# Pooling band products moved to split float32r operands in a table of their own, with a reordered tail of the last gate stream and of the output stores

A Trainium2 kernel in raw Bass, reviewed for correctness before it was run.

## The reference

~~~python
import math
import jax, jax.numpy as jnp
from jax import lax
import numpy as np
D_MODEL = 2048
BATCH = 1
SEQ = 512
DEPTH = 2
DEC_BATCH = 8
DEC_SEQ = 16
PAST_LEN = 128
CHUNK = 64
PLE_DIM = 256
POOL_W = 1024
POOL_WINDOWS = (2, 4, 8, 16)
POOL_GROUPS = len(POOL_WINDOWS)
POOL_GW = POOL_W // POOL_GROUPS
POOL_HIST = max(POOL_WINDOWS) - 1
RET_HEADS = 4
RET_DK = 256
RET_DV = 256
RET_W = RET_HEADS * RET_DV
MIX_W = POOL_W + RET_W
IN_W = 2 * POOL_W + 2 * RET_HEADS * RET_DK + 2 * RET_W
ROPE_BASE = 10000.0
EPS = 1e-6
GN_EPS = 1e-5
kernel_name = 'hymba_pool_retnet_streaming_step'
def rmsnorm(x, g):
    x32 = x.astype(jnp.float32)
    y = x32 * lax.rsqrt(jnp.mean(x32 * x32, axis=-1, keepdims=True) + EPS)
    return (y * g.astype(jnp.float32)).astype(x.dtype)
def rotary(x, pos):
    half = x.shape[-1] // 2
    inv = 1.0 / (ROPE_BASE ** (jnp.arange(half, dtype=jnp.float32) / half))
    ang = pos[:, None] * inv[None, :]
    cos = jnp.cos(ang)[None, :, None, :]
    sin = jnp.sin(ang)[None, :, None, :]
    x32 = x.astype(jnp.float32)
    x1, x2 = x32[..., :half], x32[..., half:]
    return jnp.concatenate([x1 * cos - x2 * sin, x1 * sin + x2 * cos], axis=-1)
def pool_mix(u, hist, offset, w_pool, pool_scale):
    B, L, _ = u.shape
    u32 = u.astype(jnp.float32)
    z = jnp.concatenate([hist.astype(jnp.float32), u32], axis=1)
    cs = jnp.concatenate([jnp.zeros((B, 1, POOL_W), jnp.float32),
                          jnp.cumsum(z, axis=1)], axis=1)
    pos = (offset + jnp.arange(L)).astype(jnp.float32)
    outs = []
    for g, w in enumerate(POOL_WINDOWS):
        sl = slice(g * POOL_GW, (g + 1) * POOL_GW)
        s = cs[:, POOL_HIST + 1:POOL_HIST + 1 + L, sl] - cs[:, POOL_HIST + 1 - w:POOL_HIST + 1 - w + L, sl]
        cnt = jnp.minimum(jnp.float32(w), pos + 1.0)
        outs.append(s / cnt[None, :, None])
    pooled = jnp.concatenate(outs, axis=-1) - u32
    pooled = pooled.reshape(B, L, POOL_GROUPS, POOL_GW)
    y = jnp.einsum('blgc,gcd->blgd', pooled, w_pool.astype(jnp.float32)).reshape(B, L, POOL_W)
    y = y * pool_scale.astype(jnp.float32)
    new_hist = z[:, -POOL_HIST:, :].astype(hist.dtype)
    return y, new_hist
def retention(q, k, v, S0):
    B, L, H, _ = q.shape
    C = min(CHUNK, L)
    nC = L // C
    lg = jnp.log(1.0 - 2.0 ** (-5.0 - jnp.arange(H, dtype=jnp.float32)))
    idx = jnp.arange(C, dtype=jnp.float32)
    diff = idx[:, None] - idx[None, :]
    D = jnp.where(diff[None] >= 0, jnp.exp(jnp.maximum(diff, 0.0)[None] * lg[:, None, None]), 0.0)
    q_decay = jnp.exp((idx[None, :] + 1.0) * lg[:, None])
    k_decay = jnp.exp((C - 1.0 - idx[None, :]) * lg[:, None])
    chunk_decay = jnp.exp(C * lg)
    def to_chunks(t):
        return t.reshape(B, nC, C, H, t.shape[-1]).transpose(1, 0, 3, 2, 4)
    qs, ks, vs = to_chunks(q), to_chunks(k), to_chunks(v.astype(jnp.float32))
    def step(S, inp):
        qc, kc, vc = inp
        scores = jnp.einsum('bhnd,bhmd->bhnm', qc, kc) * D[None]
        o_in = jnp.einsum('bhnm,bhmv->bhnv', scores, vc)
        o_x = jnp.einsum('bhnd,bhdv->bhnv', qc * q_decay[None, :, :, None], S)
        S_new = S * chunk_decay[None, :, None, None] + jnp.einsum(
            'bhmd,bhmv->bhdv', kc * k_decay[None, :, :, None], vc)
        return S_new, o_in + o_x
    S_fin, o = lax.scan(step, S0.astype(jnp.float32), (qs, ks, vs))
    o = o.transpose(1, 0, 3, 2, 4).reshape(B, L, H, RET_DV)
    return o, S_fin.astype(S0.dtype)
def layer(h, p_i, hist, S0, offset, g_mix, w_in, w_pool, pool_scale, g_gn, w_out, g_ple, w_pg, w_ple):
    B, L, _ = h.shape
    hn = rmsnorm(h, g_mix)
    z = hn @ w_in
    u, gp, q, k, v, gr = jnp.split(z, 6, axis=-1)
    y_pool, new_hist = pool_mix(u, hist, offset, w_pool, pool_scale)
    y_pool = y_pool * jax.nn.silu(gp.astype(jnp.float32))
    pos = (offset + jnp.arange(L)).astype(jnp.float32)
    qr = rotary(q.reshape(B, L, RET_HEADS, RET_DK), pos)
    kr = rotary(k.reshape(B, L, RET_HEADS, RET_DK), pos) * (RET_DK ** -0.5)
    o, S_new = retention(qr, kr, v.reshape(B, L, RET_HEADS, RET_DV), S0)
    mu = jnp.mean(o, axis=-1, keepdims=True)
    var = jnp.mean(jnp.square(o - mu), axis=-1, keepdims=True)
    o = ((o - mu) * lax.rsqrt(var + GN_EPS)).reshape(B, L, RET_W) * g_gn.astype(jnp.float32)
    o = o * jax.nn.silu(gr.astype(jnp.float32))
    mix = jnp.concatenate([y_pool, o], axis=-1).astype(h.dtype)
    h = h + mix @ w_out
    gate = jax.nn.sigmoid((rmsnorm(h, g_ple) @ w_pg).astype(jnp.float32))
    h = h + (gate * (p_i @ w_ple).astype(jnp.float32)).astype(h.dtype)
    return h, new_hist, S_new
def trunk(x, p, hist0, S0, offset, g_mix, w_in, w_pool, pool_scale, g_gn, w_out, g_ple, w_pg, w_ple, g_final):
    h = x
    hists, states = [], []
    for i in range(DEPTH):
        h, nh, ns = layer(h, p[i], hist0[i], S0[i], offset, g_mix[i], w_in[i], w_pool[i],
                          pool_scale[i], g_gn[i], w_out[i], g_ple[i], w_pg[i], w_ple[i])
        hists.append(nh)
        states.append(ns)
    return rmsnorm(h, g_final), jnp.stack(hists, axis=0), jnp.stack(states, axis=0)
def setup_inputs(seed: int = 0) -> dict:
    key = jax.random.key(seed)
    ks = jax.random.split(key, 20)
    f32 = jnp.float32
    nrm = lambda k, s, sc: jax.random.normal(k, s, f32) * sc
    return {
        'x_prompt': nrm(ks[0], (BATCH, SEQ, D_MODEL), 1.0),
        'x_sample': nrm(ks[1], (DEC_BATCH, DEC_SEQ, D_MODEL), 1.0),
        'p_prompt': nrm(ks[2], (DEPTH, BATCH, SEQ, PLE_DIM), 1.0),
        'p_sample': nrm(ks[3], (DEPTH, DEC_BATCH, DEC_SEQ, PLE_DIM), 1.0),
        'state_pool': nrm(ks[4], (DEPTH, DEC_BATCH, POOL_HIST, POOL_W), 1.0),
        'state_ret': nrm(ks[5], (DEPTH, DEC_BATCH, RET_HEADS, RET_DK, RET_DV), 0.1),
        'g_mix': 1.0 + nrm(ks[6], (DEPTH, D_MODEL), 0.02),
        'w_in': nrm(ks[7], (DEPTH, D_MODEL, IN_W), D_MODEL ** -0.5),
        'w_pool': nrm(ks[8], (DEPTH, POOL_GROUPS, POOL_GW, POOL_GW), POOL_GW ** -0.5),
        'pool_scale': 1.0 + nrm(ks[9], (DEPTH, POOL_W), 0.02),
        'g_gn': 1.0 + nrm(ks[10], (DEPTH, RET_W), 0.02),
        'w_out': nrm(ks[11], (DEPTH, MIX_W, D_MODEL), MIX_W ** -0.5),
        'g_ple': 1.0 + nrm(ks[12], (DEPTH, D_MODEL), 0.02),
        'w_pg': nrm(ks[13], (DEPTH, D_MODEL, D_MODEL), D_MODEL ** -0.5),
        'w_ple': nrm(ks[14], (DEPTH, PLE_DIM, D_MODEL), PLE_DIM ** -0.5),
        'g_final': 1.0 + nrm(ks[15], (D_MODEL,), 0.02),
    }
def reference(x_prompt, x_sample, p_prompt, p_sample, state_pool, state_ret, g_mix, w_in, w_pool,
              pool_scale, g_gn, w_out, g_ple, w_pg, w_ple, g_final):
    hist0 = jnp.zeros((DEPTH, BATCH, POOL_HIST, POOL_W), x_prompt.dtype)
    S0 = jnp.zeros((DEPTH, BATCH, RET_HEADS, RET_DK, RET_DV), x_prompt.dtype)
    y_prompt, new_pool_prompt, new_ret_prompt = trunk(
        x_prompt, p_prompt, hist0, S0, 0, g_mix, w_in, w_pool, pool_scale, g_gn, w_out,
        g_ple, w_pg, w_ple, g_final)
    y_sample, new_pool_sample, new_ret_sample = trunk(
        x_sample, p_sample, state_pool, state_ret, PAST_LEN, g_mix, w_in, w_pool, pool_scale,
        g_gn, w_out, g_ple, w_pg, w_ple, g_final)
    return (y_prompt, y_sample, new_pool_prompt, new_ret_prompt, new_pool_sample, new_ret_sample)
_drawn_inputs = setup_inputs
def setup_inputs(seed=0):
    import zlib
    import numpy as np
    out = dict(_drawn_inputs(seed))
    spreads = {}
    factors = {'pool_scale': 6.807, 'g_gn': 6.091, 'g_ple': 8.0, 'g_final': 2.746}
    for name, (base, spread) in spreads.items():
        noise = np.random.default_rng([zlib.crc32(name.encode()), seed]).standard_normal(out[name].shape)
        drawn = base * np.exp(spread * noise) if base else spread * noise
        out[name] = __import__('jax').numpy.asarray(drawn.astype(out[name].dtype))
    for name, factor in factors.items():
        out[name] = (out[name] * factor).astype(out[name].dtype)
    return out
~~~

## The kernel before

This version passed the check below.

Parts that the change does not touch are left out, as marked.

~~~python
from contextlib import ExitStack
import concourse.bass as bass
from concourse import mybir
F32 = mybir.dt.float32
F32R = mybir.dt.float32r
ALU = mybir.AluOpType
ACT = mybir.ActivationFunctionType
P = 128
D = 2048
DEPTH = 2
NT = 5
TOK = NT * P
NPT = 4
SB, SL = 8, 16
HEADS = 4
DH = 256
HIST = 15
WINDOWS = (2, 4, 8, 16)
PAST = 128
PLE = 256
NW = 512
KT = D // P
PAIRS = KT // 2
EPS, GN_EPS = 1e-6, 1e-5
G_HEAD = 3
G_OUT = D // NW
G_LAYER = HEADS * G_HEAD + 2 * G_OUT
M_LAYER = G_LAYER * PAIRS
T_UNITS = 20
H_UNITS = 30
PT_UNITS = 4
PLE_UNITS = 6
S_PRO = 0
S_HEAD = S_PRO + T_UNITS
S_OUT = S_HEAD + HEADS * H_UNITS
S_PG0 = S_OUT + T_UNITS + PT_UNITS
S_PG = S_PG0 + T_UNITS + PLE_UNITS
S_LAYER = S_PG + (G_OUT - 1) * PLE_UNITS
U_BAND, U_MAP, U_QT, U_KT, U_SC = 0, 3, 6, 9, 12
U_O = (14, 20, 22, 25)
U_D = (15, 21, 23, 26)
SQUARES = 2 * NT + 2 * NT + 3 * NT
FINISHED = (slice(0, 1024), slice(1024, D - NW))
H_ADDS = G_OUT - 1 + NT
U_DS = (16, 17, 18, 19, 24, 27, 28, 29)
STAGES = NT * (HEADS + 2 * G_OUT)
C_MASKP, C_MASKS, C_BAND0, C_BAND, C_PREV, C_BANDS, C_HISTS = (i * P for i in range(7))
C_D = 7 * P
C_D2 = C_D + NT
C_VP = C_D2 + NT
C_GP, C_GS = C_VP + 1, C_VP + 2
C_KS = C_GS + 1
C_HEAD = C_KS + 4
SPREAD = [0]
for _b in range(SB - 1):
    SPREAD.append(SPREAD[_b] + max(P - SL * (_b + 1), SL * (_b + 1)))
SPREAD_W = SPREAD[-1] + P
STACK = 3 * SL
STACK_BASE = 64
PC_MIX, PC_OUT, PC_PLE, PC_LAYER = 0, KT, 2 * KT, 3 * KT
PARAMS = (("g_mix", PC_MIX, KT), ("pool_scale", PC_OUT, KT // 2), ("g_gn", PC_OUT + KT // 2, KT // 2),
          ("g_ple", PC_PLE, KT))
K_PLAIN = tuple(range(KT))
K_OUT = (0, 1, 2, 3, 4, 5, 8, 9, 10, 11, 12, 13, 6, 7, 14, 15)
T_ORDER = {ks: [u for i in range(KT) for u in [(ks[i],)] + ([ks[i:i + 4]] if i % 4 == 0 else [])]
           for ks in (K_PLAIN, K_OUT)}
T_PROMPT = tuple(i + (i + 3) // 4 for i in range(KT))
T_SAMPLE = {i: i + i // 4 + 1 for i in range(0, KT, 4)}
T_FIRST = 3
def t_slot(s):
    return range(min(T_FIRST + 2 * s, T_UNITS), min(T_FIRST + 2 * s + 2, T_UNITS))
def build(nc, a):
    with ExitStack() as ctx:
        def sb(name, shape, dt=F32):
            return ctx.enter_context(nc.sbuf_tensor(name, shape, dt))
        def shared(first, second):
            with nc.sbuf_tensor(*first) as one_tensor:
                pass
            return one_tensor, sb(*second)
        def psum(name, shape):
            return ctx.enter_context(nc.psum_tensor(name, shape, F32))
        def sem(name):
            return ctx.enter_context(nc.semaphore(name))
        H = sb("H", [P, NT, D])
# ... lines 85 to 89 left out
        Z = sb("Z", [P, NT, NW])
        qT, pT_hi = shared(("qT", [P, 2, TOK], F32), ("pT_hi", [P, 2, TOK], F32R))
        kT, pT_lo = shared(("kT", [P, 2, TOK], F32), ("pT_lo", [P, 2, TOK], F32R))
        ST = sb("ST", [P, NT, P])
        Sp = sb("Sp", [P, 2, DH])
        vd = sb("vd", [P, 2, DH])
        P5, X = shared(("P5", [P, NT, PLE], F32), ("X", [P, 4, NW], F32R))
        qTm = sb("qTm", [P, 2, SPREAD_W])
        Ss = sb("Ss", [P, 4, 2, DH])
        head = sb("head", [P, C_HEAD])
        rope = sb("rope", [P, NT, DH])
        stage = sb("stage", [P, 2, NW])
        ident = sb("ident", [P, P])
        par = sb("par", [P, DEPTH * PC_LAYER])
        parl = sb("parl", [P, PC_LAYER])
        primer = sb("primer", [P, 1])
        ssq = sb("ssq", [P, NT, 2])
        ssq_last = sb("ssq_last", [P, NT, 3])
        ms = sb("ms", [P, NT])
        ms_last = sb("ms_last", [P, NT])
        rstd = sb("rstd", [P, NT])
        mhalf = sb("mhalf", [P, NT])
        st6 = sb("st6", [P, NT, 6])
        mv = sb("mv", [P, NT, 2])
        gv = sb("gv", [P, NT])
        gp = sb("gp", [P, NT])
        gr = sb("gr", [P, NT])
        tA, tB = ST[:, 0:2], ST[:, 2:4]
        pooledT, wpool, hist = kT, Sp, vd[:, 1]
        wple_hi, wple_lo = X[:, 0:2], X[:, 2:4]
        kv_hi, kv_lo = stage[:, 0].bitcast(F32R), stage[:, 1].bitcast(F32R)
        wple = Ss[:, 0:2].rearrange("p a b c -> p (a b c)").rearrange("p (k n) -> p k n", k=2)
        gfin_first = qTm[:].rearrange("p a n -> p (a n)")[:, 0:D - NW]
        gfin_last = Ss[:, 2].rearrange("p b c -> p (b c)")
        pstage = stage[:, 0, 0:P]
        acc = psum("acc", [P, NT, NW])
        side = psum("side", [P, 2, NW])
        osb = psum("osb", [P, NW])
        kv_parts = nc.dram_tensor("kv_parts", [P, 3, NW], F32, kind="Internal").ap()
        hres = nc.dram_tensor("h_residual", [TOK, D], F32, kind="Internal").ap()
# ... lines 130 to 140 left out
        t_high = sem("t_high")
        sq_done, ms_done, rstd_done, rstd_ok = sem("sq_done"), sem("ms_done"), sem("rstd_done"), sem("rstd_ok")
        rot_done = sem("rot_done")
        head_in = sem("head_in")
        upool_out = sem("upool_out")
        s_in = [sem(f"s_in{j}") for j in range(4)]
        s_out = [sem(f"s_out{j}") for j in range(4)]
        sp_out = sem("sp_out")
        qtm_in, vd_in = sem("qtm_in"), sem("vd_in")
        kv_split = sem("kv_split")
        kv_written, kv_stacked = sem("kv_written"), sem("kv_stacked")
        os_ready, os_free = sem("os_ready"), sem("os_free")
        gn_in, gn_pow = sem("gn_in"), sem("gn_pow")
        stage_free = sem("stage_free")
        hres_out, res_in = sem("hres_out"), sem("res_in")
        p_in, wple_in = sem("p_in"), sem("wple_in")
        p_high, wple_high, wple_low = sem("p_high"), sem("wple_high"), sem("wple_low")
        ch_rot, ch_gn, ch_gate, ch_ms = (sem(n) for n in ("ch_rot", "ch_gn", "ch_gate", "ch_ms"))
        gfin_in, gmul_done = sem("gfin_in"), sem("gmul_done")
# ... lines 160 to 181 left out
        def _(sp):
# ... lines 183 to 197 left out
                        for p in range(PAIRS):
                            src = view[one(l, 1), :, ks[2 * p]:ks[2 * p] + 2, one(g * NW, NW)]
                            sp.wait_ge(w_lo, m0 + p + 1)
                            for kk in range(2):
                                sp.dma_start(raw[:, p % 2, kk, :], src[:, :, kk].rearrange("l p c -> p (l c)")) \
                                    .then_inc(w_landed[p % 2], 16)
            for t in range(NT):
                dst = a["y_prompt"][0, t * P:(t + 1) * P, :] if t < NPT else \
                    a["y_sample"].rearrange("b s n -> (b s) n")
                for done, cols in ((y_first, slice(0, D - NW)), (y_last, slice(D - NW, D))):
                    sp.wait_ge(done, t + 1)
                    sp.dma_start(dst[:, cols], H[:, t, cols]).then_inc(y_out, 16)
            sp.wait_ge(y_out, 32 * NT)
        @block.gpsimd
        def _(po):
            po.wait_ge(const_in, 16 * (1 + len(PARAMS)))
            for c in range(1, 4):
                load_x(po, c)
            for t in range(NT):
                po.dma_start(rope[:, t], a["c_rope"][:, t]).then_inc(s_out[t] if t < 4 else sp_out, 16)
            po.memset(qTm[:], 0.0).then_inc(zeroed, 1)
            po.memset(mhalf[:], -0.5).then_inc(zeroed, 1)
# ... lines 220 to 224 left out
            with po.Fori(0, DEPTH) as l:
                for c in range(4):
                    po.wait_ge(x_in[c], 32)
                    po.wait_ge(h_upd, l * H_ADDS + (1 if c < 3 else 1 + NT))
                    settle(po)
                    cols = slice(c * NW, (c + 1) * NW)
                    po.dma_start(hres_v[:, :, cols], H[:, :, cols]).then_inc(hres_out, 16)
                rsqrt(l * 2 + 1)
                settle(po)
                with po.Fori(0, HEADS) as h:
                    hh = po.snap(l * HEADS + h)
                    s0 = po.snap(l * S_LAYER + h * H_UNITS + S_HEAD)
                    po.wait_ge(stage_free, l * STAGES + h * NT + 2)
                    settle(po)
                    po.dma_start(head[:], a["c_head"][one(h, 1)].rearrange("o p c -> p (o c)")).then_inc(head_in, 16)
                    po.wait_ge(sp_out, hh * 16 + 16)
                    settle(po)
                    po.dma_start(wpool[:], w_pool_v[one(l, 1), one(h, 1)].rearrange("l g p k c -> p (l g k) c")) \
                        .then_inc(head_in, 16)
                    po.dma_start(hist[0:SB * HIST, :], hist_v[one(l, 1), :, one(h * DH, DH)]
                                 .rearrange("l r c -> r (l c)")).then_inc(head_in, 16)
                    def load_state(b, n):
                        po.wait_ge(s_out[b % 4], (hh * 2 + n) * 16 + 16)
                        settle(po)
                        po.dma_start(Ss[:, b % 4], st_v[one(l, 1), b, one(h, 1)]
# ... lines 250 to 255 left out
                    for b in range(4):
                        load_state(b, 0)
                    po.wait_ge(acc_out, l * (G_LAYER * NT) + h * (G_HEAD * NT) + 2 * NT)
                    settle(po)
                    po.dma_start(a["new_pool_prompt"][one(l, 1), 0, :, one(h * DH, DH)].rearrange("l r c -> r (l c)"),
                                 Z[P - HIST:P, NPT - 1, 0:DH]).then_inc(upool_out, 16)
                    for b in range(SB):
                        po.dma_start(a["new_pool_sample"][one(l, 1), b, :, one(h * DH, DH)]
# ... lines 264 to 271 left out
                    po.dma_start(nsp_v[one(l, 1), 0, one(h, 1)].rearrange("l h p k c -> p (l h k) c"),
                                 Sp[:]).then_inc(sp_out, 16)
                    po.wait_ge(gn_in, hh + 1)
                    settle(po)
                    nc.gpsimd.tensor_tensor(gp[:], gv[:], mhalf[:], ALU.pow).then_inc(gn_pow, 1)
# ... lines 277 to 280 left out
                po.dma_start(P5[:, 0:NPT, :], a["p_prompt"][one(l, 1)].rearrange("l b (t p) c -> p (l b t) c", p=P)) \
                    .then_inc(p_in, 16)
                po.dma_start(P5[:, NPT, :], a["p_sample"][one(l, 1)].rearrange("l b s c -> (l b s) c")).then_inc(p_in, 16)
                po.wait_ge(hres_out, l * 64 + 64)
                settle(po)
                with po.Fori(0, G_OUT) as g:
                    po.wait_ge(stage_free, l * STAGES + g * NT + (HEADS * NT + 2))
                    settle(po)
                    po.dma_start(Z[:], hres_v[:, :, one(g * NW, NW)]).then_inc(res_in, 16)
                for j in range(4):
                    po.wait_ge(s_out[j], (l * HEADS + HEADS) * 32 + 16)
                settle(po)
                po.dma_start(wple, w_ple_v[one(l, 1), :, :, 0:NW].rearrange("l p k c -> p (l k) c")).then_inc(wple_in, 16)
                rsqrt(l * 2 + 2)
                with po.Fori(1, G_OUT) as g:
# ... lines 296 to 316 left out
        def _(ac):
# ... lines 318 to 331 left out
            def t_hi(s0, ks, units, col):
                for u in units:
# ... lines 334 to 343 left out
                    last.then_inc(t_high, 1)
            def stream(m0, jobs=lambda s: None, pairs=PAIRS):
                for s in range(KT):
                    if s % 2 == 0 and s // 2 < pairs:
# ... lines 348 to 358 left out
            def stage_slot(n0, t):
                ac.wait_ge(stage_free, n0 + t + (2 if t == 0 else 1))
                return stage[:, t % 2]
            def wait_acc(q, t):
# ... lines 363 to 366 left out
            def to_z(q):
                for t in range(NT):
                    wait_acc(q, t)
                    nc.scalar.activation(Z[:, t], acc[:, t], ACT.Copy, scale=rstd[:, t:t + 1]).then_inc(acc_out, 1)
            def to_stage_tile(q, n0, func, scaled, t):
                slot = stage_slot(n0, t)
                wait_acc(q, t)
                nc.scalar.activation(slot, acc[:, t], func, scale=rstd[:, t:t + 1] if scaled else 1.0) \
                    .then_inc(acc_out, 1)
            def to_stage(q, n0, func, scaled):
                for t in range(NT):
                    to_stage_tile(q, n0, func, scaled, t)
            with ac.Fori(0, DEPTH) as l:
# ... lines 380 to 386 left out
                def kv_and_gates(h, extra=lambda s: None):
                    hh, m0, q0, s0 = head_regs(h)
                    def spread_q(half):
                        for b in range(SB):
                            last = nc.scalar.activation(
                                qTm[:, half, SPREAD[b] + b * SL:SPREAD[b] + (b + 1) * SL],
                                qT[:, half, NPT * P + b * SL:NPT * P + (b + 1) * SL], ACT.Copy)
                        last.then_inc(qtm_in, 1)
                    def kv_jobs(s):
                        if s == 12:
                            ac.wait_ge(zeroed, 2)
                            ac.wait_ge(side_free, s0 + U_KT + 2)
                            spread_q(0)
                        if s == 14:
                            spread_q(1)
                    stream(m0 + PAIRS, kv_jobs)
                    ac.wait_ge(side_ready, s0 + U_KT)
                    ac.wait_ge(rot_done, hh * (2 * NT) + NT)
                    ac.wait_ge(upool_out, hh * (16 * (SB + 1)) + 16 * (SB + 1))
                    to_z(ac.snap(q0 + 1))
                    def decayed_chunk(c):
                        if c >= 2:
                            ac.wait_ge(side_ready, s0 + U_D[c - 2] + 1)
                        nc.scalar.activation(vd[:, c % 2], Z[:, c, DH:NW], ACT.Copy,
                                             scale=head[:, C_VP:C_VP + 1]).then_inc(vd_in, 1)
                    def split_kv():
                        ac.wait_ge(rot_done, hh * (2 * NT) + 2 * NT)
                        ac.wait_ge(stage_free, l * STAGES + h * NT + 2)
                        nc.scalar.activation(kv_hi[:, 0:DH], Z[:, NPT, 0:DH], ACT.Copy, scale=head[:, C_KS:C_KS + 1])
                        nc.scalar.activation(kv_hi[:, DH:NW], Z[:, NPT, DH:NW], ACT.Copy).then_inc(kv_split, 1)
                    def write_kv():
                        ac.wait_ge(kv_split, hh * 2 + 2)
                        ac.wait_ge(kv_stacked, hh * 32 + 32)
                        k, v = slice(0, DH), slice(DH, NW)
                        for dst, part, cols in ((slice(0, 2), 0, k), (slice(0, 3, 2), 0, v),
# ... lines 422 to 426 left out
                    def stack_kv():
                        ac.wait_ge(kv_written, hh * 64 + 64)
                        ac.wait_ge(side_ready, s0 + U_SC)
                        for i in range(2):
                            ac.dma_start(X[i * STACK_BASE:i * STACK_BASE + STACK].bitcast(F32),
                                         kv_parts[i * (P // 2):(i + 1) * (P // 2)]
                                         .rearrange("(b j) i c -> (j i) b c", j=SL)).then_inc(kv_stacked, 16)
                    def gate_jobs(s):
                        if s == 0:
                            ac.wait_ge(head_in, hh * 48 + 48)
                            ac.wait_ge(acc_out, q0 * NT + 3 * NT)
                        for c in {0: (0, 1), 8: (2,), 11: (3,)}.get(s, ()):
                            decayed_chunk(c)
                        if s in (3, 4, 6):
                            {3: split_kv, 4: write_kv, 6: stack_kv}[s]()
                        extra(s)
                    stream(m0 + 2 * PAIRS, gate_jobs)
                    to_stage(ac.snap(q0 + 2), ac.snap(l * STAGES + h * NT), ACT.Silu, True)
                m0 = ac.snap(l * M_LAYER)
# ... lines 446 to 450 left out
                def norm_jobs(s, base, n0):
                    if s == 4:
                        ac.wait_ge(stage_free, n0 + 2)
                    if s in (6, 8, 10, 12, 13):
                        squares(base, (6, 8, 10, 12, 13).index(s))
# ... lines 456 to 486 left out
                def split_wple(g, n):
                    ac.wait_ge(wple_in, l * (16 * G_OUT) + g * 16 + 16)
                    ac.wait_ge(side_ready, n)
                    nc.scalar.activation(wple_hi, wple, ACT.Copy).then_inc(wple_high, 1)
                def later_jobs(s, g):
                    if s == 0:
# ... lines 493 to 532 left out
        def _(ve):
# ... lines 534 to 573 left out
            def rotate(ch, t, off, q):
                if ch.n:
                    ve.wait_ge(rot_done, ch.base + ch.n)
                ve.wait_ge(acc_out, q * NT + t + NT + 1)
                z = Z[:, t, off:off + DH].rearrange("p (a b) -> p a b", a=2)
                cos = rope[:, t, 0:P].unsqueeze(1).to_broadcast([P, 2, P])
# ... lines 580 to 586 left out
            for _, col, n in PARAMS:
                nc.vector.tensor_copy(par[:].rearrange("p (l k) -> p l k", l=DEPTH)[:, :, col:col + n],
                                      side[:, 0, DEPTH * col:DEPTH * (col + n)].rearrange("p (l k) -> p l k", l=DEPTH)) \
                    .then_inc(par_c, 1)
            ve.wait_ge(par_c, len(PARAMS))
            with ve.Fori(0, DEPTH) as l:
                m0 = ve.snap(l * M_LAYER)
# ... lines 594 to 608 left out
                def kv_and_gates(h, extra=lambda s: None):
# ... lines 610 to 620 left out
                        return lambda bank: nc.vector.tensor_copy(
                            dst, bank[:, 0:dst.free_size()] if len(dst.shape) == 2 else
                            bank[:, 0:dst.free_size()].rearrange("p (a b) -> p a b", a=dst.shape[1]))
                    def store_map(tiles, bank):
                        dst = H[:, tiles[0]:tiles[0] + 2, one(h * DH, DH)] if len(tiles) > 1 else \
                            H[:, tiles[0], one(h * DH, DH)]
                        src = bank.rearrange("p (t c) -> p t c", t=2) if len(tiles) > 1 else bank[:, 0:DH]
                        return nc.vector.tensor_scalar(dst, src, 1.0, None, ALU.mult)
                    def kv_jobs(s):
                        for t in {0: (0, 1), 1: (2, 3), 2: (4,)}.get(s, ()):
                            rotate(rot, t, DH, q0)
                        if s == 2:
                            evac(U_BAND, copy(pooledT[:, 0, 0:NPT * P]))
                        if s == 3:
                            evac(U_BAND + 1, copy(pooledT[:, 1, 0:NPT * P]))
                        if s == 4:
                            evac(U_BAND + 2, copy(pooledT[:, :, NPT * P:TOK]))
                            ve.wait_ge(hres_out, l * 64 + 64)
                        if s == 6:
# ... lines 640 to 663 left out
                    def update(c):
                        if c == 0:
                            ve.wait_ge(sp_out, hh * 16 + 16)
                            evac(U_D[0], copy(Sp[:]))
                        else:
# ... lines 669 to 676 left out
                    def row_variance():
                        gn.wait()
                        gate(nc.vector.tensor_tensor(gv[:], mv[:, :, 1], head[:, C_D2:C_D2 + NT], ALU.mult))
                        gate.wait()
                        nc.vector.tensor_scalar(gv[:], gv[:], GN_EPS, None, ALU.add).then_inc(gn_in, 1)
                    def finish_norm():
                        ve.wait_ge(gn_pow, hh + 1)
                        gate(nc.vector.tensor_tensor(gr[:], gp[:], head[:, C_D:C_D + NT], ALU.mult))
                        gate.wait()
# ... lines 686 to 801 left out
                def pg_jobs(s):
# ... lines 803 to 807 left out
                    if s == 14:
                        mean_square(l, 1)
                def later_jobs(s, s1, g):
                    if s == 1:
                        split_wple(g)
# ... lines 813 to 826 left out
                for t in range(NT):
                    ve.wait_ge(acc_out, l * (G_LAYER * NT) + (G_LAYER * NT + t + 1))
                    nc.vector.tensor_tensor(Z[:, t], stage[:, t % 2], Z[:, t], ALU.mult).then_inc(stage_free, 1)
                    ve.wait_ge(stage_free, l * STAGES + (STAGES - NT + t + 1 + 2))
                    cols = H[:, t, D - NW:D]
                    nc.vector.tensor_tensor(cols, cols, Z[:, t], ALU.add).then_inc(h_upd, 1)
# ... lines 833 to 844 left out
            def finish_tile(t):
                ve.wait_ge(rstd_done, 2 * DEPTH + t + 1)
                cols = slice(D - NW, D)
                nc.vector.scalar_tensor_tensor(out=H[:, t, cols], in0=H[:, t, cols], scalar=rstd[:, t:t + 1],
                                               in1=gfin_last, op0=ALU.mult, op1=ALU.mult).then_inc(y_last, 1)
            for t in range(NT):
                mean_of_tile(t)
            for t in range(NT):
                finish_tile(t)
        @block.tensor
        def _(pe):
            pe.sem_inc(w_used, 2)
            pe.wait_ge(const_in, 16 * (1 + len(PARAMS)))
            n = DEPTH * PC_LAYER
            nc.tensor.transpose(side[:, 0, 0:n], pstage[0:n], ident[0:n, 0:n]).then_inc(par_t, 1)
            pe.wait_ge(par_c, len(PARAMS))
            def stream(q, ks=K_PLAIN, jobs=lambda s: None, t0=None, by_tiles=0):
                def tile(s, t):
                    k = ks[s]
                    p, kk = divmod(s, 2)
                    if s == 0:
                        pe.wait_ge(acc_out, q * NT + t + 1)
                    if t0 is not None and (t == 0 or t == NPT and s in T_SAMPLE):
                        pe.wait_ge(side_free, t0 + (T_PROMPT[s] if t == 0 else T_SAMPLE[s]) + 3)
                    tok = slice(t * P, (t + 1) * P)
                    nc.tensor.matmul(acc[:, t], Ahi[:, k, tok], Whi[:, p % 2, kk], start=(s == 0), stop=False)
                    nc.tensor.matmul(acc[:, t], Ahi[:, k, tok], Wlo[:, p % 2, kk], start=False, stop=False)
                    mm = nc.tensor.matmul(acc[:, t], Alo[:, k, tok], Whi[:, p % 2, kk], start=False,
                                          stop=(s == KT - 1))
                    if kk == 1 and t == NT - 1:
                        mm.then_inc(w_used, 1)
                    elif s == KT - 1:
                        mm.then_inc(acc_ready, 1)
                for s in range(KT - by_tiles):
                    if s % 2 == 0:
                        pe.wait_ge(w_lo, q * PAIRS + (s // 2 + 3))
                    for t in range(NT):
                        tile(s, t)
                    jobs(s)
                if by_tiles:
                    for s in range(KT - by_tiles, KT):
                        jobs(s)
                    pe.wait_ge(w_lo, q * PAIRS + PAIRS + 2)
                    for t in range(NT):
                        for s in range(KT - by_tiles, KT):
                            tile(s, t)
            def open_unit(s0, u):
                pe.wait_ge(side_free, s0 + u + 1)
                return side[:, u % 2]
            def turn_h(s0, ks, units):
                for u in units:
                    unit = T_ORDER[ks][u]
                    bank = open_unit(s0, u)
                    for j in range(4):
                        t, k = (j, unit[0]) if len(unit) == 1 else (NPT, unit[j])
                        last = nc.tensor.transpose(bank[:, j * P:(j + 1) * P], H[:, t, k * P:(k + 1) * P], ident[:])
                    last.then_inc(side_ready, 1)
            def mm(out, lhsT, rhs, start=True, stop=True):
                return nc.tensor.matmul(out, lhsT, rhs, start=start, stop=stop)
            with pe.Fori(0, DEPTH) as l:
# ... lines 905 to 908 left out
                def first_jobs(s):
                    for u in t_slot(s):
                        pe.wait_ge(x_in[T_ORDER[K_PLAIN][u][-1] // 4], 32)
                        if u == T_PROMPT[12]:
                            pe.wait_ge(h_upd, l * H_ADDS + 1 + NT)
                        turn_h(s0, K_PLAIN, (u,))
                stream(pe.snap(l * G_LAYER), jobs=first_jobs, t0=s0)
                def kv_and_gates(h, extra=lambda s: None):
                    hh = pe.snap(l * HEADS + h)
                    q0 = pe.snap(l * G_LAYER + h * G_HEAD)
                    s0 = pe.snap(l * S_LAYER + h * H_UNITS + S_HEAD)
                    z0 = pe.snap(hh * (2 * NT))
                    def band(c):
                        bank = open_unit(s0, U_BAND + c)
                        for j in range(NPT if c < 2 else 2):
                            t, ch = (j, c) if c < 2 else (NPT, j)
                            out = bank[:, j * P:(j + 1) * P]
                            cols = slice(ch * P, (ch + 1) * P)
                            if t == 0:
                                last = mm(out, Z[:, 0, cols], head[:, C_BAND0:C_BAND0 + P])
                            elif t < NPT:
                                mm(out, Z[:, t, cols], head[:, C_BAND:C_BAND + P], stop=False)
                                last = mm(out, Z[:, t - 1, cols], head[:, C_PREV:C_PREV + P], start=False)
                            else:
                                r = SB * HIST
                                mm(out, Z[:, t, cols], head[:, C_BANDS:C_BANDS + P], stop=False)
                                last = mm(out, hist[0:r, cols], head[0:r, C_HISTS:C_HISTS + P], start=False)
                        last.then_inc(side_ready, 1)
                    def pool_map(i):
                        bank = open_unit(s0, U_MAP + i)
                        for j, t in enumerate(((0, 1), (2, 3), (4,))[i]):
                            for c in range(2):
                                last = mm(bank[:, j * DH:(j + 1) * DH], pooledT[:, c, t * P:(t + 1) * P],
                                          wpool[:, c], start=(c == 0), stop=(c == 1))
                        last.then_inc(side_ready, 1)
                    def turn(u, i, off):
                        bank = open_unit(s0, u + i)
                        for j in range(NPT if i < 2 else 2):
                            t, half = (j, i) if i < 2 else (NPT, j)
                            last = nc.tensor.transpose(bank[:, j * P:(j + 1) * P],
                                                       Z[:, t, off + half * P:off + (half + 1) * P], ident[:])
                        last.then_inc(side_ready, 1)
                    def kv_jobs(s):
                        if s == 2:
                            pe.wait_ge(acc_out, q0 * NT + 2 * NT)
                            pe.wait_ge(head_in, hh * 48 + 48)
                            band(0)
                        if s == 3:
                            band(1)
                        if s == 4:
                            band(2)
                        if s == 6:
                            pe.wait_ge(side_free, s0 + U_MAP + 2)
                            pool_map(0)
                            pool_map(1)
# ... lines 964 to 986 left out
                    def update(c):
                        bank = open_unit(s0, U_D[c])
                        pe.wait_ge(vd_in, hh * NPT + c + 1)
                        for half in range(2):
                            last = mm(bank[:, half * DH:(half + 1) * DH], Z[:, c, half * P:(half + 1) * P],
                                      vd[:, c % 2])
                        last.then_inc(side_ready, 1)
                    def stream_output(b):
                        pe.wait_ge(s_in[b % 4], hh * 32 + 16 * (b // 4 + 1))
                        for half in range(2):
                            last = mm(osb[:, 0:DH], qTm[:, half, SPREAD[b]:SPREAD[b] + P], Ss[:, b % 4, half], start=False,
# ... lines 998 to 1000 left out
                    def stream_update(b):
                        bank = open_unit(s0, U_DS[b])
                        if b == 0:
                            pe.wait_ge(kv_stacked, hh * 32 + 64)
                        block_rows = slice(b // 4 * STACK_BASE, b // 4 * STACK_BASE + STACK)
                        kv = X[block_rows, b % 4]
# ... lines 1007 to 1061 left out
                def out_jobs(s):
                    for u in t_slot(s):
                        if T_ORDER[K_OUT][u][0] == K_OUT[12] and len(T_ORDER[K_OUT][u]) == 1:
                            pe.wait_ge(stage_free, l * STAGES + (HEADS * NT + 2))
                        turn_h(s_out0, K_OUT, (u,))
                    if s == 12:
# ... lines 1068 to 1079 left out
                def next_turns(s):
                    if s == 12:
                        pe.wait_ge(stage_free, l * STAGES + ((HEADS + G_OUT - 1) * NT + 2))
                    turn_h(s0, K_PLAIN, {12: (0,), 13: (1,), 14: (2,)}.get(s, ()))
                stream(pe.snap(q0 + (G_OUT - 1)), K_OUT, next_turns)
                q0 = pe.snap(l * G_LAYER + HEADS * G_HEAD + G_OUT)
                def ple(s1, u0, i):
                    bank = open_unit(s1, u0 + i)
                    t = min(i, NPT)
# ... lines 1089 to 1096 left out
                def pg_jobs(s):
                    for u in t_slot(s):
                        if u == T_PROMPT[12]:
                            pe.wait_ge(stage_free, l * STAGES + ((HEADS + G_OUT) * NT + 2))
                        turn_h(s0, K_PLAIN, (u,))
                    if s == 9:
# ... lines 1103 to 1105 left out
                stream(q0, jobs=pg_jobs, t0=s0)
                def later_jobs(s, s1, g):
                    if s == 3:
                        pe.wait_ge(wple_low, l * G_OUT + g + 1)
                    if s % 2 and 3 <= s <= 13:
                        ple(s1, 0, s // 2 - 1)
                with pe.Fori(1, G_OUT - 1) as g:
                    s1 = pe.snap(l * S_LAYER + g * PLE_UNITS + (S_PG - PLE_UNITS))
                    stream(pe.snap(q0 + g), jobs=lambda s: later_jobs(s, s1, g))
                s1 = pe.snap(l * S_LAYER + S_LAYER - PLE_UNITS)
                stream(pe.snap(q0 + (G_OUT - 1)), jobs=lambda s: later_jobs(s, s1, G_OUT - 1), by_tiles=4)
_INS = ["x_prompt", "x_sample", "p_prompt", "p_sample", "state_pool", "state_ret", "g_mix", "w_in", "w_pool",
        "pool_scale", "g_gn", "w_out", "g_ple", "w_pg", "w_ple", "g_final"]
_OUTS = [("y_prompt", (1, 512, D)), ("y_sample", (SB, SL, D)),
         ("new_pool_prompt", (DEPTH, 1, HIST, HEADS * DH)), ("new_ret_prompt", (DEPTH, 1, HEADS, DH, DH)),
         ("new_pool_sample", (DEPTH, SB, HIST, HEADS * DH)), ("new_ret_sample", (DEPTH, SB, HEADS, DH, DH))]
def _tables():
    import numpy as np
    n = np.arange(P)
    pos = np.concatenate([np.arange(NPT * P), PAST + np.arange(P) % SL]).astype(np.float32)
    half = DH // 2
    inv = np.float32(1.0) / (np.float32(10000.0) ** (np.arange(half, dtype=np.float32) / np.float32(half)))
    ang = (pos[:, None] * inv[None, :].astype(np.float32)).astype(np.float32).astype(np.float64)
    rope = np.concatenate([np.cos(ang), np.sin(ang)], axis=1).reshape(NT, P, DH).transpose(1, 0, 2)
    head = np.zeros((HEADS, P, C_HEAD))
    b, i = n // SL, n % SL
    same = b[:, None] == b[None, :]
    key_scale = DH ** -0.5
    for h in range(HEADS):
        g = 1.0 - 2.0 ** (-5.0 - h)
        t = head[h]
        t[:, C_MASKP:C_MASKP + P] = (n[:, None] <= n[None, :]) * g ** -(n[:, None] + 1.0) * key_scale
        t[:, C_MASKS:C_MASKS + P] = (same & (i[:, None] <= i[None, :])) * g ** -(i[:, None] + 1.0) * key_scale
        t[:, C_D:C_D + NPT] = (g ** (n + 1.0))[:, None]
        t[:, C_D + NPT] = g ** (i + 1.0)
        t[:, C_D2:C_D2 + NT] = t[:, C_D:C_D + NT] ** 2
        t[:, C_VP] = g ** (P - 1.0 - n) * key_scale
        t[:, C_GP], t[:, C_GS] = g ** P, g ** SL
        t[:, C_KS] = g ** (SL - 1.0 - i) * key_scale
        w = WINDOWS[h]
        inside = (n[:, None] <= n[None, :]) & (n[:, None] > n[None, :] - w)
        eye = np.eye(P)
        t[:, C_BAND0:C_BAND0 + P] = inside / np.minimum(w, n + 1.0)[None, :] - eye
        t[:, C_BAND:C_BAND + P] = inside / w - eye
        t[:, C_PREV:C_PREV + P] = (n[:, None] - P > n[None, :] - w) / w
        t[:, C_BANDS:C_BANDS + P] = (same & inside) / w - eye
        r = np.arange(SB * HIST)
        t[0:SB * HIST, C_HISTS:C_HISTS + P] = ((r // HIST)[:, None] == b[None, :]) & \
            ((r % HIST - HIST)[:, None] > i[None, :] - w)
        t[0:SB * HIST, C_HISTS:C_HISTS + P] /= w
    return {"c_ident": np.eye(P, dtype=np.float32), "c_rope": rope.astype(np.float32),
            "c_head": head.astype(np.float32)}
def kernel(**inputs):
    import numpy as _np
    import concourse.bacc as _bacc
    from concourse import mybir as _mybir
    from concourse.bass_utils import run_bass_kernel_spmd as _run
    nc = _bacc.Bacc("TRN2", target_bir_lowering=False, num_devices=1)
    arrays, a = {}, {}
    for name, value in [(n, inputs[n]) for n in _INS] + list(_tables().items()):
        value = _np.ascontiguousarray(value)
        arrays[f"in_{name}"] = value
        a[name] = nc.dram_tensor(f"in_{name}", value.shape, _mybir.dt.from_np(value.dtype), kind="ExternalInput").ap()
    for name, shape in _OUTS:
        a[name] = nc.dram_tensor(f"out_{name}", shape, F32, kind="ExternalOutput").ap()
# ... lines 1171 to 1174 left out
~~~

## The change

The pooling band products run as float32r matmuls instead of fp32. The inputs `u` and the pool history are split into high and low float32r parts, and the band matrices become a separate float32r table whose only inexact band is itself split in two. The parts live in memory that is idle at that point (`X`, `pT_hi`, the first half of `stage`), so SBUF grows by only about 512 bytes per partition. In the last gate stream of a layer, TensorE works on the second-last weight pair for tiles 0 and 1 while the last pair is still being split, and the final stores send the last columns first.

~~~diff
--- before.py
+++ after.py
@@ -43,15 +43,17 @@
 FINISHED = (slice(0, 1024), slice(1024, D - NW))
 H_ADDS = G_OUT - 1 + NT
 U_DS = (16, 17, 18, 19, 24, 27, 28, 29)
 STAGES = NT * (HEADS + 2 * G_OUT)
-C_MASKP, C_MASKS, C_BAND0, C_BAND, C_PREV, C_BANDS, C_HISTS = (i * P for i in range(7))
-C_D = 7 * P
+C_MASKP, C_MASKS = 0, P
+C_D = 2 * P
 C_D2 = C_D + NT
 C_VP = C_D2 + NT
 C_GP, C_GS = C_VP + 1, C_VP + 2
 C_KS = C_GS + 1
 C_HEAD = C_KS + 4
+B_FIRST, B_FIRST_LO, B_TILE, B_PREV, B_SAMPLE, B_HIST = range(6)
+C_BANDS = 6 * P
 SPREAD = [0]
 for _b in range(SB - 1):
     SPREAD.append(SPREAD[_b] + max(P - SL * (_b + 1), SL * (_b + 1)))
 SPREAD_W = SPREAD[-1] + P
@@ -97,9 +99,10 @@
         qTm = sb("qTm", [P, 2, SPREAD_W])
         Ss = sb("Ss", [P, 4, 2, DH])
         head = sb("head", [P, C_HEAD])
         rope = sb("rope", [P, NT, DH])
-        stage = sb("stage", [P, 2, NW])
+        bands = sb("bands", [P, C_BANDS], F32R)
+        hist_parts, stage = shared(("hist_parts", [P, 2, DH], F32R), ("stage", [P, 2, NW], F32))
         ident = sb("ident", [P, P])
         par = sb("par", [P, DEPTH * PC_LAYER])
         parl = sb("parl", [P, PC_LAYER])
         primer = sb("primer", [P, 1])
@@ -115,8 +118,10 @@
         gp = sb("gp", [P, NT])
         gr = sb("gr", [P, NT])
         tA, tB = ST[:, 0:2], ST[:, 2:4]
         pooledT, wpool, hist = kT, Sp, vd[:, 1]
+        u_hi = X[:].rearrange("p a b -> p (a b)")[:, 0:NT * DH].rearrange("p (t c) -> p t c", t=NT)
+        u_lo = pT_hi[:].rearrange("p a b -> p (a b)").rearrange("p (t c) -> p t c", t=NT)
         wple_hi, wple_lo = X[:, 0:2], X[:, 2:4]
         kv_hi, kv_lo = stage[:, 0].bitcast(F32R), stage[:, 1].bitcast(F32R)
         wple = Ss[:, 0:2].rearrange("p a b c -> p (a b c)").rearrange("p (k n) -> p k n", k=2)
         gfin_first = qTm[:].rearrange("p a n -> p (a n)")[:, 0:D - NW]
@@ -146,8 +151,9 @@
         s_in = [sem(f"s_in{j}") for j in range(4)]
         s_out = [sem(f"s_out{j}") for j in range(4)]
         sp_out = sem("sp_out")
         qtm_in, vd_in = sem("qtm_in"), sem("vd_in")
+        u_high, u_low = sem("u_high"), sem("u_low")
         kv_split = sem("kv_split")
         kv_written, kv_stacked = sem("kv_written"), sem("kv_stacked")
         os_ready, os_free = sem("os_ready"), sem("os_free")
         gn_in, gn_pow = sem("gn_in"), sem("gn_pow")
@@ -203,9 +209,9 @@
                                     .then_inc(w_landed[p % 2], 16)
             for t in range(NT):
                 dst = a["y_prompt"][0, t * P:(t + 1) * P, :] if t < NPT else \
                     a["y_sample"].rearrange("b s n -> (b s) n")
-                for done, cols in ((y_first, slice(0, D - NW)), (y_last, slice(D - NW, D))):
+                for done, cols in ((y_last, slice(D - NW, D)), (y_first, slice(0, D - NW))):
                     sp.wait_ge(done, t + 1)
                     sp.dma_start(dst[:, cols], H[:, t, cols]).then_inc(y_out, 16)
             sp.wait_ge(y_out, 32 * NT)
         @block.gpsimd
@@ -236,8 +242,10 @@
                     s0 = po.snap(l * S_LAYER + h * H_UNITS + S_HEAD)
                     po.wait_ge(stage_free, l * STAGES + h * NT + 2)
                     settle(po)
                     po.dma_start(head[:], a["c_head"][one(h, 1)].rearrange("o p c -> p (o c)")).then_inc(head_in, 16)
+                    po.dma_start(bands[:], a["c_bands"][one(h, 1)].rearrange("o p c -> p (o c)").bitcast(F32R)) \
+                        .then_inc(head_in, 16)
                     po.wait_ge(sp_out, hh * 16 + 16)
                     settle(po)
                     po.dma_start(wpool[:], w_pool_v[one(l, 1), one(h, 1)].rearrange("l g p k c -> p (l g k) c")) \
                         .then_inc(head_in, 16)
@@ -392,8 +400,16 @@
                                 qTm[:, half, SPREAD[b] + b * SL:SPREAD[b] + (b + 1) * SL],
                                 qT[:, half, NPT * P + b * SL:NPT * P + (b + 1) * SL], ACT.Copy)
                         last.then_inc(qtm_in, 1)
                     def kv_jobs(s):
+                        if s == 0:
+                            ac.wait_ge(acc_out, q0 * NT + 2 * NT)
+                            nc.scalar.activation(u_hi, Z[:, :, 0:DH], ACT.Copy).then_inc(u_high, 1)
+                        if s == 1:
+                            ac.wait_ge(head_in, hh * 64 + 64)
+                            ac.wait_ge(stage_free, l * STAGES + h * NT + 2)
+                            nc.scalar.activation(hist_parts[0:SB * HIST, 0], hist[0:SB * HIST], ACT.Copy) \
+                                .then_inc(u_high, 1)
                         if s == 12:
                             ac.wait_ge(zeroed, 2)
                             ac.wait_ge(side_free, s0 + U_KT + 2)
                             spread_q(0)
@@ -432,9 +448,9 @@
                                          kv_parts[i * (P // 2):(i + 1) * (P // 2)]
                                          .rearrange("(b j) i c -> (j i) b c", j=SL)).then_inc(kv_stacked, 16)
                     def gate_jobs(s):
                         if s == 0:
-                            ac.wait_ge(head_in, hh * 48 + 48)
+                            ac.wait_ge(head_in, hh * 64 + 64)
                             ac.wait_ge(acc_out, q0 * NT + 3 * NT)
                         for c in {0: (0, 1), 8: (2,), 11: (3,)}.get(s, ()):
                             decayed_chunk(c)
                         if s in (3, 4, 6):
@@ -626,8 +642,17 @@
                             H[:, tiles[0], one(h * DH, DH)]
                         src = bank.rearrange("p (t c) -> p t c", t=2) if len(tiles) > 1 else bank[:, 0:DH]
                         return nc.vector.tensor_scalar(dst, src, 1.0, None, ALU.mult)
                     def kv_jobs(s):
+                        if s == 0:
+                            ve.wait_ge(u_high, hh * 2 + 1)
+                            nc.vector.tensor_tensor(u_lo, Z[:, :, 0:DH], u_hi.bitcast(F32), ALU.subtract) \
+                                .then_inc(u_low, 1)
+                        if s == 1:
+                            ve.wait_ge(u_high, hh * 2 + 2)
+                            r = slice(0, SB * HIST)
+                            nc.vector.tensor_tensor(hist_parts[r, 1], hist[r], hist_parts[r, 0].bitcast(F32),
+                                                    ALU.subtract).then_inc(u_low, 1)
                         for t in {0: (0, 1), 1: (2, 3), 2: (4,)}.get(s, ()):
                             rotate(rot, t, DH, q0)
                         if s == 2:
                             evac(U_BAND, copy(pooledT[:, 0, 0:NPT * P]))
@@ -857,9 +882,9 @@
             pe.wait_ge(const_in, 16 * (1 + len(PARAMS)))
             n = DEPTH * PC_LAYER
             nc.tensor.transpose(side[:, 0, 0:n], pstage[0:n], ident[0:n, 0:n]).then_inc(par_t, 1)
             pe.wait_ge(par_c, len(PARAMS))
-            def stream(q, ks=K_PLAIN, jobs=lambda s: None, t0=None, by_tiles=0):
+            def stream(q, ks=K_PLAIN, jobs=lambda s: None, t0=None, by_tiles=False):
                 def tile(s, t):
                     k = ks[s]
                     p, kk = divmod(s, 2)
                     if s == 0:
@@ -874,20 +899,23 @@
                     if kk == 1 and t == NT - 1:
                         mm.then_inc(w_used, 1)
                     elif s == KT - 1:
                         mm.then_inc(acc_ready, 1)
-                for s in range(KT - by_tiles):
+                for s in range(KT - (4 if by_tiles else 0)):
                     if s % 2 == 0:
                         pe.wait_ge(w_lo, q * PAIRS + (s // 2 + 3))
                     for t in range(NT):
                         tile(s, t)
                     jobs(s)
                 if by_tiles:
-                    for s in range(KT - by_tiles, KT):
+                    for s in range(KT - 4, KT):
                         jobs(s)
+                    for t in (0, 1):
+                        tile(KT - 4, t)
+                        tile(KT - 3, t)
                     pe.wait_ge(w_lo, q * PAIRS + PAIRS + 2)
                     for t in range(NT):
-                        for s in range(KT - by_tiles, KT):
+                        for s in range(KT - (2 if t < 2 else 4), KT):
                             tile(s, t)
             def open_unit(s0, u):
                 pe.wait_ge(side_free, s0 + u + 1)
                 return side[:, u % 2]
@@ -924,16 +952,19 @@
                             t, ch = (j, c) if c < 2 else (NPT, j)
                             out = bank[:, j * P:(j + 1) * P]
                             cols = slice(ch * P, (ch + 1) * P)
                             if t == 0:
-                                last = mm(out, Z[:, 0, cols], head[:, C_BAND0:C_BAND0 + P])
+                                products = ((u_hi[:, 0], B_FIRST), (u_hi[:, 0], B_FIRST_LO), (u_lo[:, 0], B_FIRST))
                             elif t < NPT:
-                                mm(out, Z[:, t, cols], head[:, C_BAND:C_BAND + P], stop=False)
-                                last = mm(out, Z[:, t - 1, cols], head[:, C_PREV:C_PREV + P], start=False)
+                                products = ((u_hi[:, t], B_TILE), (u_lo[:, t], B_TILE),
+                                            (u_hi[:, t - 1], B_PREV), (u_lo[:, t - 1], B_PREV))
                             else:
-                                r = SB * HIST
-                                mm(out, Z[:, t, cols], head[:, C_BANDS:C_BANDS + P], stop=False)
-                                last = mm(out, hist[0:r, cols], head[0:r, C_HISTS:C_HISTS + P], start=False)
+                                products = ((u_hi[:, t], B_SAMPLE), (u_lo[:, t], B_SAMPLE),
+                                            (hist_parts[0:SB * HIST, 0], B_HIST), (hist_parts[0:SB * HIST, 1], B_HIST))
+                            for i, (rows, band_of) in enumerate(products):
+                                n = rows.shape[0]
+                                last = mm(out, rows[:, cols], bands[0:n, band_of * P:(band_of + 1) * P],
+                                          start=(i == 0), stop=(i == len(products) - 1))
                         last.then_inc(side_ready, 1)
                     def pool_map(i):
                         bank = open_unit(s0, U_MAP + i)
                         for j, t in enumerate(((0, 1), (2, 3), (4,))[i]):
@@ -950,9 +981,10 @@
                         last.then_inc(side_ready, 1)
                     def kv_jobs(s):
                         if s == 2:
                             pe.wait_ge(acc_out, q0 * NT + 2 * NT)
-                            pe.wait_ge(head_in, hh * 48 + 48)
+                            pe.wait_ge(head_in, hh * 64 + 64)
+                            pe.wait_ge(u_low, hh * 2 + 2)
                             band(0)
                         if s == 3:
                             band(1)
                         if s == 4:
@@ -1112,9 +1144,9 @@
                 with pe.Fori(1, G_OUT - 1) as g:
                     s1 = pe.snap(l * S_LAYER + g * PLE_UNITS + (S_PG - PLE_UNITS))
                     stream(pe.snap(q0 + g), jobs=lambda s: later_jobs(s, s1, g))
                 s1 = pe.snap(l * S_LAYER + S_LAYER - PLE_UNITS)
-                stream(pe.snap(q0 + (G_OUT - 1)), jobs=lambda s: later_jobs(s, s1, G_OUT - 1), by_tiles=4)
+                stream(pe.snap(q0 + (G_OUT - 1)), jobs=lambda s: later_jobs(s, s1, G_OUT - 1), by_tiles=True)
 _INS = ["x_prompt", "x_sample", "p_prompt", "p_sample", "state_pool", "state_ret", "g_mix", "w_in", "w_pool",
         "pool_scale", "g_gn", "w_out", "g_ple", "w_pg", "w_ple", "g_final"]
 _OUTS = [("y_prompt", (1, 512, D)), ("y_sample", (SB, SL, D)),
          ("new_pool_prompt", (DEPTH, 1, HIST, HEADS * DH)), ("new_ret_prompt", (DEPTH, 1, HEADS, DH, DH)),
@@ -1127,8 +1159,9 @@
     inv = np.float32(1.0) / (np.float32(10000.0) ** (np.arange(half, dtype=np.float32) / np.float32(half)))
     ang = (pos[:, None] * inv[None, :].astype(np.float32)).astype(np.float32).astype(np.float64)
     rope = np.concatenate([np.cos(ang), np.sin(ang)], axis=1).reshape(NT, P, DH).transpose(1, 0, 2)
     head = np.zeros((HEADS, P, C_HEAD))
+    bands = np.zeros((HEADS, P, C_BANDS))
     b, i = n // SL, n % SL
     same = b[:, None] == b[None, :]
     key_scale = DH ** -0.5
     for h in range(HEADS):
@@ -1144,18 +1177,18 @@
         t[:, C_KS] = g ** (SL - 1.0 - i) * key_scale
         w = WINDOWS[h]
         inside = (n[:, None] <= n[None, :]) & (n[:, None] > n[None, :] - w)
         eye = np.eye(P)
-        t[:, C_BAND0:C_BAND0 + P] = inside / np.minimum(w, n + 1.0)[None, :] - eye
-        t[:, C_BAND:C_BAND + P] = inside / w - eye
-        t[:, C_PREV:C_PREV + P] = (n[:, None] - P > n[None, :] - w) / w
-        t[:, C_BANDS:C_BANDS + P] = (same & inside) / w - eye
+        first = (inside / np.minimum(w, n + 1.0)[None, :] - eye).astype(np.float32)
+        high = (first.view(np.uint32) & np.uint32(0xFFFFF000)).view(np.float32)
         r = np.arange(SB * HIST)
-        t[0:SB * HIST, C_HISTS:C_HISTS + P] = ((r // HIST)[:, None] == b[None, :]) & \
-            ((r % HIST - HIST)[:, None] > i[None, :] - w)
-        t[0:SB * HIST, C_HISTS:C_HISTS + P] /= w
+        from_hist = np.zeros((P, P))
+        from_hist[0:SB * HIST] = (((r // HIST)[:, None] == b[None, :]) &
+                                  ((r % HIST - HIST)[:, None] > i[None, :] - w)) / w
+        bands[h] = np.stack([high, first - high, inside / w - eye, (n[:, None] - P > n[None, :] - w) / w,
+                             (same & inside) / w - eye, from_hist], axis=1).reshape(P, C_BANDS)
     return {"c_ident": np.eye(P, dtype=np.float32), "c_rope": rope.astype(np.float32),
-            "c_head": head.astype(np.float32)}
+            "c_head": head.astype(np.float32), "c_bands": bands.astype(np.float32)}
 def kernel(**inputs):
     import numpy as _np
     import concourse.bacc as _bacc
     from concourse import mybir as _mybir
~~~

## The check

The check is the build for the chip, then a run in the instruction-level simulator with its race detector on. The run must end, and the outputs must be finite and agree with the reference within bounds. The ways it can end:

A. it passes
B. a data race: two accesses to the same memory (SBUF, PSUM or DRAM) that nothing orders, a PSUM bank conflict among them
C. a semaphore race: a wait that different increments can meet, or an increment or clear that is not ordered with a wait and can change what the wait sees
D. deadlock or hang: instructions wait on each other for ever, whether the build finds the cycle, the simulator stops, or the run times out
E. NaN or inf turns up in an output or on the way
F. wrong values: finite, but they differ from the reference by more than the check allows
G. a read of memory that was never written or still holds another tile's data, or an access out of bounds
H. the build refuses the kernel: no space, an operand or instruction that the hardware rules do not allow, or a check of the builder such as low-precision accumulation
I. the chip stops the program with an error

## The review, before the run

**Weight pairs in the `by_tiles` tail (least trust).** The regular loop takes pair s//2 only after `pe.wait_ge(w_lo, q * PAIRS + (s // 2 + 3))`. The offset follows from a starting value of 2, which agrees with `sp.wait_ge(w_lo, m0 + p + 1)` before a raw slot is reloaded.
- The shortened loop ends at s = 11, so its last wait is at s = 10, for `q * PAIRS + 8`. That covers pairs 0 to 5.
- The new code then runs `tile(KT - 4, t)` and `tile(KT - 3, t)` for t = 0 and 1. These read `Whi[:, 0]` and `Wlo[:, 0]` as pair 6, which needs `q * PAIRS + 9`.
- The next wait, `q * PAIRS + PAIRS + 2` = +10, comes after those twelve matmuls. Before the change it preceded all of them.
- `tile` itself waits only on `acc_out` at s = 0, and on `side_free` when `t0` is set. Neither applies here.

Only the jobs run in between could supply the order. `later_jobs` acts at s = 13, where `ple(s1, 0, 5)` opens its bank on `side_free >= s1 + 6`, meaning unit 3 was evacuated. That orders pair 6 only if VectorE evacuates unit 3 after issuing its low split of pair 6. Unit 3 is produced at s = 9. Whether VectorE has passed pair 6 by then depends on how far it splits ahead, which is in omitted lines. Nothing shown closes this. Without that accidental edge, the ScalarE and VectorE writes of slot 0 race with TensorE's reads, which may also see pair 4.

**`u_hi` in `X`.** ScalarE writes it after evacuating stream q0, so TensorE has finished that stream and, as far as shown, the earlier `stream_update` reads. VectorE reads it after `u_high`, TensorE after `u_low`. The later DMA into `X` waits for `side_ready, s0 + U_SC`, past all bands. Safe.

**`u_lo` in `pT_hi`/`qT`.** The size is 5 × 256 = 2 × 640. Old `qT` readers precede `u_high`. The new `qT` evacuation follows unit 6, after bands 0 to 2 in TensorE order. Safe.

**`hist_parts` in `stage[:, 0]`.** The write waits for `stage_free, l * STAGES + h * NT + 2`. `split_kv` overwrites it only in the gate stream, after `side_ready, s0 + U_KT`. `hist` in `vd[:, 1]` is rewritten by `decayed_chunk(1)` behind the same wait. Safe.

**Counts.**
- `head_in` gets four DMAs per head, and the visible waits use `hh * 64 + 64`.
- `u_high` and `u_low` get two increments per head, against waits of `hh * 2 + 1` and `hh * 2 + 2`.

**Deadlock.** ScalarE now waits for `head_in` at s = 1 of the kv stream. That needs the previous head's `stage_free` and `sp_out`. TensorE already needed these at s = 2, and the visible VectorE jobs at s = 0 and 1 were only rotations. No cycle found.

**Bands reload.** The pool queue waits for the previous head's stage tiles, which follow its gate stream and hence its band reads. Safe.

**PSUM.** The groups in one bank are consecutive, each with one `start` and one `stop`. The split tail keeps each tile in its own bank, and `w_used` still increments at t = 4. Safe.

**Build rules.** The DMA to a float32r destination is issued from GpSimd. The Trainium skill's page "DMA: Bandwidth & Descriptors" says such a destination always casts and that casts belong to that queue. SBUF comes to roughly 212,000 bytes per partition plus small padding, assuming the omitted declarations are the two A buffers and three weight buffers. "SBUF — State Buffer" gives about 208 KiB (212,992 bytes). Tight but plausible.

**Numerics.** All bands except the first are dyadic and exact. `high` keeps 11 mantissa bits, and `first - high` fits in the rest. The dropped low-by-low term is about 2^-24. Table layout and the 120-row history slices agree.

**Output stores.** Swapping `y_last` and `y_first` changes only the waiting order of a queue nobody depends on.

Chances: A 20%, B 69%, C 1%, D 2%, E 0.5%, F 4%, G 1%, H 2%, I 0.5%.

Forecast: B

## The result

The version failed with a data race.

~~~text
RaceCondition: Single-core race (core 0)
READ(Whi) without proper synchronization with prior op WRITE(Whi) which is Activation instruction #511, but this READ is only synchronized with Activation instructions through #508.
Prior Instruction I-2774 : ACT Activation wait:S[w_used]>=R[Activation_tmp_2771] out=[dt.float32r@Whi_set:[[2048, 128], [1, 1024]]] in=[dt.float32@raw_set:[[2048, 128], [1, 1024]], 0, 1, 0] func=ActivationFunctionType.Copy  update:S[w_hi]++1
Current Instruction I-9438 :  PE Matmult out=[dt.float32@acc_set:[[2560, 128], [1, 512]]] in=[dt.float32r@Whi_set:[[2048, 128], [1, 512]], dt.float32r@Ahi_set+7680:[[10240, 128], [1, 128]]] start_tensor_calc=False stop_tensor_calc=False tile_size=(128, 128) tile_position=(0, 0) 
~~~

## The repair

A later version passed the same check. Against the failing version:

~~~diff
--- before.py
+++ after.py
@@ -903,18 +903,19 @@
                 for s in range(KT - (4 if by_tiles else 0)):
                     if s % 2 == 0:
                         pe.wait_ge(w_lo, q * PAIRS + (s // 2 + 3))
                     for t in range(NT):
                         tile(s, t)
                     jobs(s)
                 if by_tiles:
                     for s in range(KT - 4, KT):
                         jobs(s)
+                    pe.wait_ge(w_lo, q * PAIRS + PAIRS + 1)
                     for t in (0, 1):
                         tile(KT - 4, t)
                         tile(KT - 3, t)
                     pe.wait_ge(w_lo, q * PAIRS + PAIRS + 2)
                     for t in range(NT):
                         for s in range(KT - (2 if t < 2 else 4), KT):
                             tile(s, t)
             def open_unit(s0, u):
                 pe.wait_ge(side_free, s0 + u + 1)
~~~

## Why

**The lines.** The shortened tail of `stream` on TensorE causes the fault:

`for t in (0, 1):` / `tile(KT - 4, t)` / `tile(KT - 3, t)`

These lines stand before `pe.wait_ge(w_lo, q * PAIRS + PAIRS + 2)`. In `tile`, `divmod(s, 2)` turns s = 12 and 13 into pair 6, which lives in slot `p % 2` = 0.

**The arithmetic.** The regular loop waits for `q * PAIRS + (s // 2 + 3)`. Pair 5 (s = 10) needs +8, pair 6 (s = 12) needs +9 and pair 7 (s = 14) needs +10. With `by_tiles` set, the loop ends at s = 11, so the last wait passed is +8. The next one is +10, and it comes after the twelve new matmuls. In this stream TensorE has no wait for +9.

The version before ran no tail tile until +10 had been reached, which covers +9 as well. Moving four tiles ahead of that wait took away the only wait shown that ordered them.

**The order of events.**
1. TensorE finishes pair 4 in slot 0 at s = 9, t = 4 and increments `w_used`.
2. That increment is what lets ScalarE refill slot 0 with the high part of pair 6. The prior instruction in the message waits on `w_used`, writes 1024 elements at offset 0 of `Whi_set` and increments `w_hi`.
3. TensorE runs s = 10 and 11 and the jobs of 12 to 15, then reads slot 0.

**The message.** The reading matmul takes 512 elements at offset 0 of `Whi`, which is slot 0, first half. Its other operand is `Ahi_set+7680`. With 640 tokens per k, 7680 / 640 = 12, so this is k = 12 and tile 0. With `K_PLAIN` that is s = 12. In `K_OUT`, k = 12 sits at position 10, which is pair 5 in slot 1, so that order is excluded. The other `K_PLAIN` streams wait for +9 before s = 12. The read is therefore the first matmul of `tile(KT - 4, 0)`. TensorE was ordered after ScalarE only through #508, and the write is #511.

The `side_free` wait inside `ple` at s = 13 is the only other wait shown in the tail. It did not carry the order.

**The repair.** One line is added: `pe.wait_ge(w_lo, q * PAIRS + PAIRS + 1)`. PAIRS is 8, so this is +9, the value the regular loop uses for pair 6. It is placed after the jobs and before the first early tile. It cures the fault, because the reads now follow the completed split of the pair they use. The early start is kept: tiles 0 and 1 still run on pair 6 before pair 7 is awaited at +10. The repair touches nothing else. The float32r bands, the split of `u` and the history, the `head_in` counts and the store order all stayed and passed the check.

**Not settled.** The message does not say in which layer the read fell or which wait brought TensorE to #508. The same tiles also read `Wlo[:, 0]` with no wait on `w_lo` for pair 6 before them. The tool named only `Whi`, so a race on `Wlo` is inferred from the code. The lines that split the weights on ScalarE and VectorE are left out.

## On a chip

It could do harm on a chip: TensorE might multiply by pair 4's weights, still in slot 0, or by a half-written pair 6, giving wrong values with no error. The Trainium skill's page "Trainium Architecture — The Big Picture" says the engines run independently and that unsynchronised access to the same memory is a real hazard. Nothing shown tells whether ScalarE and VectorE would in practice finish pair 6 before TensorE reached it.

## The review in hindsight

The review was right, in its letter and in its place. The deciding step was to count the waits against the pairs: "its last wait is at s = 10, for `q * PAIRS + 8`", against pair 6, "which needs `q * PAIRS + 9`". The message confirms slot 0 of `Whi` and k = 12, and the repair adds exactly the missing +9.

It also looked for another ordering edge, through `side_free` in `ple`, and declined to count on it: "Nothing shown closes this." The run shows that this edge did not order the read after ScalarE's write. No real flaw in the review stands out.

## What to carry to other kernels

When work is moved ahead of a wait to gain overlap, recompute for each moved instruction the semaphore value it needs and look for a wait on the same engine, for that value or a higher one, before it. A later wait for a higher count protects only what comes after it, so when the work that stood behind it is split, check whether the moved part needs a wait of its own. In a double-buffered slot, the release of the old contents is what allows the overwrite to start, so an early read there needs its own proof that the new contents are complete.
